# A change to a kernel

A Trainium2 kernel in Tile. Each change is traced through the code before it is run; then its result is given, and at the end why.

## The inputs

From the reference program:

~~~python
D_MODEL = 1024
BATCH = 1
SEQ = 256
DEPTH = 2
HEAD_DIM = 64
MLA_HEADS = D_MODEL // 2 // HEAD_DIM
MLA_NOPE = 64
MLA_ROPE = 32
MLA_QK = MLA_NOPE + MLA_ROPE
MLA_V = HEAD_DIM
Q_LORA = 3 * D_MODEL // 8
KV_LORA = D_MODEL // 4
ROPE_THETA = 10000.0
Q_BLOCK = 128
DIL_HEADS = D_MODEL // 2 // HEAD_DIM
DIL_HD = HEAD_DIM
DIL_PATTERNS = ((128, 1), (512, 4), (2048, 16))
DIL_Q_BLOCK = 64
N_BUCKETS = 32
MAX_DIST = 1024
MIX_WIDTH = MLA_HEADS * MLA_V + DIL_HEADS * DIL_HD
IN_SPLITS = (Q_LORA, KV_LORA, MLA_ROPE, DIL_HEADS * DIL_HD, DIL_HEADS * DIL_HD, DIL_HEADS * DIL_HD)
IN_WIDTH = sum(IN_SPLITS)
D_FF = 2816
CONV_W = 3
EPS = 1e-6
kernel_name = "hybrid_mla_dilated_convffn_encoder"
_drawn_inputs = setup_inputs
def setup_inputs(seed: int = 0) -> dict:
    key = jax.random.key(seed)
    ks = jax.random.split(key, 24)
    f32 = jnp.float32
    nrm = lambda k, shape, s: jax.random.normal(k, shape, f32) * s
    gain = lambda k, shape: 1.0 + 0.02 * jax.random.normal(k, shape, f32)
    L = DEPTH
    x = jax.random.normal(ks[0], (BATCH, SEQ, D_MODEL), f32)
    positions = jnp.arange(SEQ, dtype=jnp.int32)[None, :] + jax.random.randint(ks[1], (BATCH, 1), 0, 1024, dtype=jnp.int32)
    return {
        "x": x,
        "positions": positions,
        "rel_bias": nrm(ks[2], (N_BUCKETS, DIL_HEADS), 0.5),
        "attn_norm": gain(ks[3], (L, D_MODEL)),
        "w_in": nrm(ks[4], (L, D_MODEL, IN_WIDTH), D_MODEL ** -0.5),
        "g_cq": gain(ks[5], (L, Q_LORA)),
        "g_ckv": gain(ks[6], (L, KV_LORA)),
        "w_uq": nrm(ks[7], (L, Q_LORA, MLA_HEADS * MLA_QK), Q_LORA ** -0.5),
        "w_ukv": nrm(ks[8], (L, KV_LORA, MLA_HEADS * (MLA_NOPE + MLA_V)), KV_LORA ** -0.5),
        "g_mla_q": gain(ks[9], (L, MLA_QK)),
        "g_mla_k": gain(ks[10], (L, MLA_QK)),
        "g_dil_q": gain(ks[11], (L, DIL_HD)),
        "g_dil_k": gain(ks[12], (L, DIL_HD)),
        "w_out": nrm(ks[13], (L, MIX_WIDTH, D_MODEL), MIX_WIDTH ** -0.5),
        "ffn_norm": gain(ks[14], (L, D_MODEL)),
        "w_up": nrm(ks[15], (L, D_MODEL, 2 * D_FF), D_MODEL ** -0.5),
        "conv_w": nrm(ks[16], (L, CONV_W, 2 * D_FF), CONV_W ** -0.5),
        "conv_b": nrm(ks[17], (L, 2 * D_FF), 0.01),
        "w_down": nrm(ks[18], (L, D_FF, D_MODEL), D_FF ** -0.5),
    }
def setup_inputs(seed=0):
    import zlib
    import numpy as np
    out = dict(_drawn_inputs(seed))
    spreads = {}
    factors = {'attn_norm': 7.98,
     'g_cq': 8.0,
     'g_ckv': 8.0,
     'g_mla_q': 8.0,
     'g_mla_k': 8.0,
     'g_dil_q': 8.0,
     'g_dil_k': 8.0,
     'conv_b': 5.464,
     'ffn_norm': 3.145}
    for name, (base, spread) in spreads.items():
        noise = np.random.default_rng([zlib.crc32(name.encode()), seed]).standard_normal(out[name].shape)
        drawn = base * np.exp(spread * noise) if base else spread * noise
        out[name] = __import__('jax').numpy.asarray(drawn.astype(out[name].dtype))
    for name, factor in factors.items():
        out[name] = (out[name] * factor).astype(out[name].dtype)
    return out
~~~

## The kernel

This version passes the check below. Parts that the changes do not touch are left out, as marked.

~~~python
import math
from contextlib import ExitStack
import numpy as np
import concourse.bass as bass
import concourse.tile as tile
from concourse import mybir
from concourse._compat import with_exitstack
F32 = mybir.dt.float32
F32R = mybir.dt.float32r
I32 = mybir.dt.int32
AF = mybir.ActivationFunctionType
ALU = mybir.AluOpType
AX = mybir.AxisListType
PSUM = bass.MemoryType.PSUM
DRAM = bass.MemoryType.DRAM
P = 128
D_MODEL = 1024
SEQ = 256
DEPTH = 2
HEADS = 8
HD = 64
NOPE = 64
ROPE = 32
QK = NOPE + ROPE
Q_LORA = 384
KV_LORA = 256
D_FF = 2816
NF = D_FF // P
EPS = 1e-6
N_BUCKETS = 32
MAX_DIST = 1024
ROPE_THETA = 10000.0
PATTERNS = ((128, 1), (512, 4), (2048, 16))
W_BUFS = 8
W_SLACK = 2
LO_LAG = 2
RAW_BUFS = 3
RAW_COLS = 2048
FFN_LAG = 2
FFN_HOLD = 4
ATT_SPLIT = 15
OUT_ORDER = (4, 5, 6, 7, 0, 1, 2, 3)
O_CQ, O_CKV, O_Q, O_K, O_V = 0, 384, 672, 1184, 1696
def ffn_order():
    o = []
    for j in range(NF):
        o += [("gate", j), ("up", j)]
        if FFN_LAG <= j < NF + FFN_LAG - FFN_HOLD:
            o.append(("down", j - FFN_LAG))
    return o + [("down", j) for j in range(NF - FFN_HOLD, NF)]
FFN_AT = {u: i for i, u in enumerate(ffn_order())}
def layer_units():
    u = []
    for o in (O_Q, O_K, O_V):
        u += [("in", tuple(range(2 * i, 2 * i + 2)), o, 512) for i in range(4)]
    u += [("in", tuple(range(2 * i, 2 * i + 2)), O_CQ, 384) for i in range(4)]
    u += [("in", k, O_CKV, 288) for k in ((0, 1, 2), (3, 4, 5), (6, 7))]
    u += [("uq", (i,), 0, 768) for i in range(3)]
    u += [("ukv", (i,), 0, 1024) for i in range(2)]
    u += [("out", (i,), 0, 1024) for i in OUT_ORDER]
    for kind, j in ffn_order():
        if kind == "down":
            u.append(("down", (j,), 0, 1024))
        else:
            u.append(("up", tuple(range(8)), j * P + (D_FF if kind == "up" else 0), P))
    return u
def stream_plan():
    units = [(l, *u, len(u[1]) * u[3]) for l in range(DEPTH) for u in layer_units()]
    tiles, cur, width = [], [], 0
    for i, u in enumerate(units):
        limit = u[-1] if i < 2 else RAW_COLS
        if cur and width + u[-1] > limit:
            tiles.append((cur, width))
# ... lines 74 to 78 left out
PRM = {}
def _prm_layout():
    c = 0
    for l in range(DEPTH):
        for name, n in (("attn_norm", 8), ("ffn_norm", 8), ("g_cq", 3), ("g_ckv", 2),
                        ("conv_w", 3 * 44), ("conv_b", 44), ("g_dil_q", 1), ("g_dil_k", 1),
                        ("g_mla_q", 1), ("g_mla_k", 1), ("rope_q", 32), ("rope_k", 32)):
            PRM[name, l] = (c, c + n)
            c += n
    return c
N_PRM = _prm_layout()
# ... lines 90 to 92 left out
    half = N_BUCKETS // 2
# ... lines 94 to 104 left out
class Weights:
# ... lines 106 to 111 left out
        for t, (us, _) in enumerate(self.tiles):
# ... lines 113 to 116 left out
    def load(self):
        if self.n_load == len(self.tiles):
            return
        t = self.n_load
        cols = self.tiles[t][1]
        r = self.raw_pool.tile([P, RAW_COLS], F32, name=f"raw{t}", tag="raw")
        self.nc.sync.dma_start(r[:, :cols], bass.AP(
            tensor=self.wpk.tensor, offset=self.wpk.offset + self.offset, ap=[[cols, P], [1, cols]]))
        self.offset += P * cols
        self.raw[t] = r
        self.n_load += 1
    def split_hi(self):
        u = self.n_hi
        t, o, _ = self.where[u]
        n = self.units[u][-1]
        hi = self.w_pool.tile([P, 1024], F32R, name=f"wh{u}", tag="whi")
        self.nc.scalar.activation(hi[:, :n], self.raw[t][:, o:o + n], AF.Copy)
        self.parts[u] = [hi]
        self.n_hi += 1
    def split_lo(self):
# ... lines 137 to 139 left out
        hi = self.parts[u][0]
        lo = self.w_pool.tile([P, 1024], F32R, name=f"wl{u}", tag="wlo")
# ... lines 142 to 145 left out
        if last:
            del self.raw[t]
            self.load()
    def fill(self, most=1):
        limit = min(len(self.units), self.n_done + W_BUFS - W_SLACK)
        for _ in range(most):
            if self.n_hi < limit:
                self.split_hi()
            if self.n_lo < self.n_hi - LO_LAG:
                self.split_lo()
    def get(self, u):
        while self.n_hi <= u:
            self.split_hi()
        while self.n_lo <= u:
            self.split_lo()
        return self.parts[u]
    def done(self, u):
        assert u == self.n_done
        del self.parts[u]
        self.n_done += 1
def spread(main, side, first=0):
    out, k = [], 0
    n = len(main) - first
    for i, m in enumerate(main):
        out.append(m)
        if i >= first:
            upto = (i - first + 1) * len(side) // n
            out += side[k:upto]
            k = upto
    return out + side[k:]
@with_exitstack
def encoder(ctx: ExitStack, tc: tile.TileContext, wpk, x, prm, cst, oh, rb, pos, out):
    nc = tc.nc
    one = ctx.enter_context(tc.tile_pool(name="one", bufs=1))
    rawp = ctx.enter_context(tc.tile_pool(name="rawp", bufs=RAW_BUFS))
    wp = ctx.enter_context(tc.tile_pool(name="wp", bufs=W_BUFS))
    work = ctx.enter_context(tc.tile_pool(name="work", bufs=2))
    psa = ctx.enter_context(tc.tile_pool(name="psa", bufs=1, space=PSUM))
    dram = ctx.enter_context(tc.tile_pool(name="dram", bufs=1, space=DRAM))
    uid = [0]
    def nm(s):
        uid[0] += 1
        return f"{s}_{uid[0]}"
    def wide():
        return work.tile([P, 512], F32, name=nm("t2"), tag="t2", bufs=7)
    def mid():
        return work.tile([P, 256], F32, name=nm("t1"), tag="t1", bufs=5)
    def nat():
        return work.tile([P, 2, 512], F32, name=nm("nat"), tag="nat", bufs=5)
    def small(n, dt=F32):
        return work.tile([P, n], dt, name=nm("s"), tag=f"s{n}_{dt}", bufs=8 if n <= 32 else 2)
    def bank():
        return psa.tile([P, 512], F32, name=nm("A"), tag="A", bufs=3)
    def obank():
        return psa.tile([P, 512], F32, name=nm("O"), tag="O", bufs=1)
    def acc():
        return psa.tile([P, 512], F32, name=nm("acc"), tag="acc", bufs=4)
    def tt(o, a, b, op):
        nc.vector.tensor_tensor(out=o, in0=a, in1=b, op=op)
    def ts(o, a, s1, op0, s2=None, op1=None):
        if op1 is None:
            nc.vector.tensor_scalar(out=o, in0=a, scalar1=s1, scalar2=None, op0=op0)
        else:
            nc.vector.tensor_scalar(out=o, in0=a, scalar1=s1, scalar2=s2, op0=op0, op1=op1)
    def stt(o, a, s, b, op0, op1):
        nc.vector.scalar_tensor_tensor(out=o, in0=a, scalar=s, in1=b, op0=op0, op1=op1)
    def act(o, a, f, **kw):
        nc.scalar.activation(o, a, f, **kw)
    def ptt(o, a, b, op):
        nc.gpsimd.tensor_tensor(out=o, in0=a, in1=b, op=op)
    def pts(o, a, s1, op0, s2=None, op1=None):
        if op1 is None:
            s2, op1 = (0.0, ALU.add) if op0 == ALU.mult else (1.0, ALU.mult)
        nc.gpsimd.tensor_scalar(out=o, in0=a, scalar1=s1, scalar2=s2, op0=op0, op1=op1)
    def pstt(o, a, s, b, op0, op1):
        t = small(a.free_size())
        t = t.rearrange("p (a b) -> p a b", b=a.shape[-1]) if len(a.shape) == 3 else t
        pts(t, a, s, op0)
        ptt(o, t, b, op1)
    mm = nc.tensor.matmul
    def rsqrt(o, v, n, neg=False):
        i1, y = small(n, I32), small(n, I32)
        ts(i1, v.bitcast(I32), 1, ALU.logical_shift_right)
# ... lines 229 to 239 left out
    W = Weights(nc, wpk, rawp, wp)
    X = one.tile([P, 2, D_MODEL], F32, name="X")
    cst_s = one.tile([P, 144], F32, name="cst_s")
    prm_s = one.tile([P, N_PRM], F32, name="prm_s")
    oh_s = wide()[:N_BUCKETS + 1]
    rb_s = one.tile([N_BUCKETS + 1, HEADS], F32, name="rb_s")
    pos_s = one.tile([P, 2], I32, name="pos_s")
# ... lines 247 to 258 left out
    ones = one.tile([P, P], F32, name="ones")
    nc.vector.memset(ones, 1.0)
    def par(name, l):
        a, b = PRM[name, l]
        return prm_s[:, a:b]
    scr = dram.tile([P, HEADS, 512], F32, name="scr")
    Bn = one.tile([P, HEADS, 384], F32, name="Bn")
    def bias_rows(h):
        pt = bank()
        mm(pt, rb_s[:, h:h + 1].to_broadcast([N_BUCKETS + 1, P]), oh_s, start=True, stop=True)
        t = wide()
        nc.vector.tensor_copy(t, pt)
        nc.scalar.dma_start(scr[:, h, :], t)
    def bias_skew():
        for g in range(2):
            nc.scalar.dma_start(Bn[:, 4 * g:4 * g + 4, :], bass.AP(
                tensor=scr.tensor, offset=scr.offset + 127 + 4 * g * 512,
                ap=[[HEADS * 512 - 1, P], [512, 4], [1, 384]]))
    cosg = one.tile([P, DEPTH, 2, 2, 32], F32, name="cosg")
    sing = one.tile([P, DEPTH, 2, 2, 32], F32, name="sing")
    def rope_tables():
        posf = small(2)
        nc.gpsimd.tensor_copy(posf, pos_s)
        r = small(32)
        for t in range(2):
            pts(r[:, 16 * t:16 * t + 16], freq, posf[:, t:t + 1], ALU.mult)
        c2 = 0.001934051513671875
        c3 = 2.0 * math.pi - 6.28125 - c2
        for grain in (4096.0, 1.0, 1.0):
            k0, k = small(32), small(32)
            magic = 1.5 * 2.0 ** 23 * grain
            pts(k0, r, 1.0 / (2.0 * math.pi), ALU.mult, magic, ALU.add)
            pts(k, k0, -magic, ALU.add)
            for c in (6.28125, c2, c3):
                r2 = small(32)
                pstt(r2, k, -c, r, ALU.mult, ALU.add)
                r = r2
        rc = small(32)
        pts(rc, r, 3.1415925, ALU.min, -3.1415925, ALU.max)
        rh = small(32)
        pts(rh, rc, 0.5, ALU.mult)
        sn, sh, cs = small(32), small(32), small(32)
        act(sn, rc, AF.Sin)
        act(sh, rh, AF.Sin)
        s2 = small(32)
        ptt(s2, sh, sh, ALU.mult)
        pts(cs, s2, -2.0, ALU.mult, 1.0, ALU.add)
        c3v = cs.rearrange("p (t f) -> p t f", t=2)
        s3v = sn.rearrange("p (t f) -> p t f", t=2)
        for l in range(DEPTH):
            for i, name in enumerate(("rope_q", "rope_k")):
                g = par(name, l)
                for half in range(2):
                    gb = g[:, 16 * half:16 * half + 16].unsqueeze(1).to_broadcast([P, 2, 16])
                    sl = slice(16 * half, 16 * half + 16)
                    ptt(cosg[:, l, i, :, sl], c3v, gb, ALU.mult)
                    if half:
                        pstt(sing[:, l, i, :, sl], s3v, -1.0, gb, ALU.mult, ALU.mult)
                    else:
                        ptt(sing[:, l, i, :, sl], s3v, gb, ALU.mult)
    gqk = one.tile([P, DEPTH, 2], F32, name="gqk")
    def gain_products():
        for l in range(DEPTH):
            ptt(gqk[:, l, 0:1], par("g_mla_q", l), par("g_mla_k", l), ALU.mult)
            ptt(gqk[:, l, 1:2], par("g_dil_q", l), par("g_dil_k", l), ALU.mult)
    def split_T(src, nk, gain, hi, lo, k0, tok):
        sl = slice(tok * P, tok * P + P)
        pt = bank()
# ... lines 327 to 336 left out
    def new_xT():
        s = State()
        s.hi = work.tile([P, 8, SEQ], F32R, name=nm("xh"), tag="xh", bufs=1)
        s.lo = work.tile([P, 8, SEQ], F32R, name=nm("xl"), tag="xl", bufs=1)
        s.ss = small(4)
        return s
    def xT_part(s, gain, tok, c):
        xs = X[:, tok, 512 * c:512 * c + 512]
        split_T(xs, 4, gain[:, 4 * c:4 * c + 4], s.hi, s.lo, 4 * c, tok)
        junk = wide()
        act(junk, xs, AF.Square, accum_out=s.ss[:, 2 * c + tok:2 * c + tok + 1])
    def xT_stats(s):
        t = small(2)
        ptt(t, s.ss[:, 0:2], s.ss[:, 2:4], ALU.add)
        s.ms = work.tile([P, 2], F32, name=nm("ms"), tag="ms", bufs=2)
        s.e1 = work.tile([P, 2], F32, name=nm("e1"), tag="e1", bufs=2)
        s.r = work.tile([P, 2], F32, name=nm("r"), tag="r", bufs=2)
        pts(s.ms, t, 1.0 / D_MODEL, ALU.mult, EPS, ALU.add)
        pts(s.e1, s.ms, EPS, ALU.mult)
        rsqrt(s.r, s.ms, 2)
    def group(units, kts, lhs, accs, width, off=0, toks_outer=False, drop=True, ktot=8):
        steps = []
        def one_step(u, ks, tok):
            hi, lo = W.get(u)
            sl = slice(tok * P, tok * P + P)
            for i, k in enumerate(ks):
                rh = hi[:, i * width[0] + off:i * width[0] + off + width[1]]
                rl = lo[:, i * width[0] + off:i * width[0] + off + width[1]]
                o = accs[tok][:, :width[1]]
                mm(o, lhs.hi[:, k, sl], rh, start=k == 0, stop=False)
                mm(o, lhs.lo[:, k, sl], rh, start=False, stop=False)
                mm(o, lhs.hi[:, k, sl], rl, start=False, stop=k == ktot - 1)
        if toks_outer:
            order = [(u, t) for t in range(2) for u in range(len(units))]
        else:
            order = [(u, t) for u in range(len(units)) for t in range(2)]
        for u, t in order:
            def step(u=u, t=t):
                one_step(units[u], kts[u], t)
                if drop and t == 1:
                    W.done(units[u])
                W.fill()
            steps.append(step)
        return steps
    def run(steps):
        for s in steps:
            s()
    def attention(l, mla, prep, vtile, pairs_out):
        gcol = gqk[:, l, 0:1] if mla else gqk[:, l, 1:2]
        st = [State() for _ in range(HEADS)]
        def transposes(i):
            if mla:
                qn, kn = prep
                pt = bank()
                for t in range(2):
                    nc.tensor.transpose(pt[:QK, t * P:t * P + P], qn[:, t, i, :], ident)
# ... lines 393 to 397 left out
            elif i % 2 == 0:
                qn, kn = prep
                pt = bank()
                for t in range(2):
                    nc.tensor.transpose(pt[:, t * P:t * P + P], qn[:, t, i * HD:(i + 2) * HD], ident)
# ... lines 403 to 407 left out
                st[i].q, st[i].k = q[:HD], k[:HD]
                st[i + 1].q, st[i + 1].k = q[HD:], k[HD:]
        def scores(i):
            s = st[i]
            ps = bank()
            for t in range(2):
                mm(ps[:, t * SEQ:(t + 1) * SEQ], s.q[:, t * P:t * P + P], s.k, start=True, stop=True)
            s.p = wide()
            mn, den, rd = small(2), small(2), small(2)
            if mla:
                nc.vector.tensor_reduce(out=mn, in_=ps.rearrange("p (t k) -> p t k", t=2), axis=AX.X, op=ALU.min)
                src = ps
            else:
                for t in range(2):
                    nc.vector.tensor_tensor_reduce(
                        out=s.p[:, t * SEQ:(t + 1) * SEQ], in0=ps[:, t * SEQ:(t + 1) * SEQ],
                        in1=Bn[:, i, P - t * P:P - t * P + SEQ], op0=ALU.add, op1=ALU.min,
                        scale=1.0, scalar=3e38, accum_out=mn[:, t:t + 1])
                src = s.p
# ... lines 427 to 444 left out
        def values(i):
# ... lines 446 to 452 left out
            if i % 2:
                m = State()
                m.hi = work.tile([P, 1, SEQ], F32R, name=nm("mh"), tag="mh", bufs=6)
                m.lo = work.tile([P, 1, SEQ], F32R, name=nm("ml"), tag="ml", bufs=6)
                act(m.hi[:, 0, :], s.o[:, :SEQ], AF.Copy)
                tt(m.lo[:, 0, :], s.o[:, :SEQ], m.hi.bitcast(F32)[:, 0, :], ALU.subtract)
                pairs_out[i // 2 + (0 if mla else 4)] = m
        steps = [lambda: transposes(0)]
        for i in range(HEADS + 2):
            def a(i=i):
                if i >= 2:
                    values(i - 2)
                if i + 1 < HEADS:
                    transposes(i + 1)
            def b(i=i):
                if 1 <= i <= HEADS:
                    turn(i - 1)
                if i < HEADS:
                    scores(i)
            steps += [a, b]
        return steps
    def layer(l, sx, late):
        u0 = l * len(layer_units())
        u_q, u_k, u_v = ([u0 + 4 * g + i for i in range(4)] for g in range(3))
        u_cq = [u0 + 12 + i for i in range(4)]
        u_ckv = [u0 + 16 + i for i in range(3)]
        u_uq = [u0 + 19 + i for i in range(3)]
        u_ukv = [u0 + 22 + i for i in range(2)]
        u_out = {k: u0 + 24 + i for i, k in enumerate(OUT_ORDER)}
        u_f = u0 + 32
        k2 = [(0, 1), (2, 3), (4, 5), (6, 7)]
        def banks(box):
            box["a"] = [acc(), acc()]
        class Accs:
            def __init__(self):
                self.a = None
            def __getitem__(self, t):
                if self.a is None:
                    self.a = [acc(), acc()]
                return self.a[t]
        qd, kd, vd = nat(), nat(), nat()
        ssd = work.tile([P, 2, 2, HEADS], F32, name=nm("ssd"), tag="ssd", bufs=1)
        fd = work.tile([P, 2, 2 * HEADS], F32, name=nm("fd"), tag="fd", bufs=1)
        def head_scale(dst, f, t):
            return f[:, 8 * t:8 * t + 8].unsqueeze(2).to_broadcast([P, HEADS, dst.shape[-1]])
        def d_evac(i, dst, t, a):
            act(dst[:, t, :], a, AF.Copy)
            sq = wide()
            act(sq, a, AF.Square)
            nc.vector.tensor_reduce(out=ssd[:, i, t, :], in_=sq.rearrange("p (h d) -> p h d", h=HEADS),
                                    axis=AX.X, op=ALU.add)
        def d_factor(i):
            v = small(16)
            e64 = small(2)
            if i == 0:
                pts(e64, sx.e1, float(HD), ALU.mult)
            for t in range(2):
                vv = v[:, 8 * t:8 * t + 8]
                if i == 0:
                    pts(vv, ssd[:, i, t, :], 1.0, ALU.mult, e64[:, t:t + 1], ALU.add)
                else:
                    pts(vv, ssd[:, i, t, :], 1.0 / HD, ALU.mult, sx.e1[:, t:t + 1], ALU.add)
            rsqrt(fd[:, i, :], v, 16, neg=i == 0)
        def d_scale(i, dst, t):
            v3 = dst[:, t, :].rearrange("p (h d) -> p h d", h=HEADS)
            tt(v3, v3, head_scale(v3, fd[:, i, :], t), ALU.mult)
        a_q, a_k, a_v = Accs(), Accs(), Accs()
        g = group(u_q, k2, sx, a_q, (512, 512), toks_outer=True)
        run(spread(g[:4], late))
        g[4]()
        d_evac(0, qd, 0, a_q[0])
        run(g[5:])
        g = group(u_k, k2, sx, a_k, (512, 512))
        g[0]()
        d_evac(0, qd, 1, a_q[1])
        run(g[1:3])
        d_factor(0)
        run(g[3:5])
        d_scale(0, qd, 0)
        g[5]()
        d_scale(0, qd, 1)
        run(g[6:])
        d_evac(1, kd, 0, a_k[0])
        g = group(u_v, k2, sx, a_v, (512, 512))
        g[0]()
        d_evac(1, kd, 1, a_k[1])
        g[1]()
        d_factor(1)
        run(g[2:5])
        d_scale(1, kd, 0)
        g[5]()
        d_scale(1, kd, 1)
        run(g[6:])
        def v_evac(t):
            act(vd[:, t, :], a_v[t], AF.Copy, scale=sx.r[:, t:t + 1])
        pairs = {}
        att_d = attention(l, False, (qd, kd), vd, pairs)
        att_d[0]()
        v_evac(0)
        v_evac(1)
        cq, ckv = nat(), nat()
        ssc = work.tile([P, 8], F32, name=nm("ssc"), tag="ssc", bufs=1)
        cqT, ckvT = State(), State()
        cqT.hi = work.tile([P, 3, SEQ], F32R, name=nm("cqh"), tag="cqh", bufs=1)
        cqT.lo = work.tile([P, 3, SEQ], F32R, name=nm("cql"), tag="cql", bufs=1)
        ckvT.hi = work.tile([P, 2, SEQ], F32R, name=nm("ckh"), tag="ckh", bufs=1)
        ckvT.lo = work.tile([P, 2, SEQ], F32R, name=nm("ckl"), tag="ckl", bufs=1)
        krs = work.tile([P, 2, 32], F32, name=nm("krs"), tag="krs", bufs=1)
        qm = work.tile([P, 2, HEADS, QK], F32, name=nm("qm"), tag="qm", bufs=1)
        km = work.tile([P, 2, HEADS, QK], F32, name=nm("km"), tag="km", bufs=1)
        vbox = []
        ssq = work.tile([P, 2, HEADS], F32, name=nm("ssq"), tag="ssq", bufs=1)
        ssk = work.tile([P, 2, HEADS], F32, name=nm("ssk"), tag="ssk", bufs=1)
        rkv = work.tile([P, 2], F32, name=nm("rkv"), tag="rkv", bufs=1)
        e2 = work.tile([P, 2], F32, name=nm("e2"), tag="e2", bufs=1)
        fq = work.tile([P, 2 * HEADS], F32, name=nm("fq"), tag="fq", bufs=1)
        fk = work.tile([P, 2 * HEADS], F32, name=nm("fk"), tag="fk", bufs=1)
        kro = work.tile([P, 2, 32], F32, name=nm("kro"), tag="kro", bufs=1)
        a_cq, a_ckv = Accs(), Accs()
        def square_sum(src, n, col):
            junk = wide()
            nc.vector.tensor_tensor_reduce(out=junk[:, :n], in0=src, in1=src, op0=ALU.mult, op1=ALU.add,
                                           scale=1.0, scalar=0.0, accum_out=ssc[:, col:col + 1])
        def cq_evac(tok):
            act(cq[:, tok, :384], a_cq[tok][:, :384], AF.Copy)
            square_sum(cq[:, tok, :384], 384, tok)
        def ckv_evac(tok):
            act(ckv[:, tok, :288], a_ckv[tok][:, :288], AF.Copy)
            square_sum(ckv[:, tok, :256], 256, 2 + tok)
        def cq_turn(tok):
            split_T(cq[:, tok, :384], 3, par("g_cq", l), cqT.hi, cqT.lo, 0, tok)
        def ckv_turn(tok):
            split_T(ckv[:, tok, :256], 2, par("g_ckv", l), ckvT.hi, ckvT.lo, 0, tok)
        def kv_scalars():
            v = small(2)
            pstt(v, ssc[:, 2:4], 1.0 / KV_LORA, sx.e1, ALU.mult, ALU.add)
            rsqrt(rkv, v, 2)
            w = small(2)
            pstt(w, ssc[:, 0:2], 1.0 / Q_LORA, sx.e1, ALU.mult, ALU.add)
            pts(e2, w, QK * EPS, ALU.mult)
        def kr_scale():
            for t in range(2):
                ts(krs[:, t, :], ckv[:, t, 256:288], sx.r[:, t:t + 1], ALU.mult)
                square_sum(krs[:, t, :], 32, 4 + t)
        def uq_evac(c, t, a):
            src = a[:, :384]
            act(qm[:, t, 4 * c:4 * c + 4, :], src.rearrange("p (h d) -> p h d", h=4), AF.Copy)
            sq = wide()
            act(sq[:, :384], src, AF.Square)
            nc.vector.tensor_reduce(out=ssq[:, t, 4 * c:4 * c + 4],
                                    in_=sq[:, :384].rearrange("p (h d) -> p h d", h=4), axis=AX.X, op=ALU.add)
        def ukv_evac(c, t, a):
            src = a.rearrange("p (h d) -> p h d", h=4)
            act(km[:, t, 4 * c:4 * c + 4, :NOPE], src[:, :, :NOPE], AF.Copy, scale=rkv[:, t:t + 1])
            sq = wide()
            sv = sq[:, :256].rearrange("p (h d) -> p h d", h=4)
            act(sv, src[:, :, :NOPE], AF.Square, scale=rkv[:, t:t + 1])
            if not vbox:
                vbox.append(nat())
            ts(vbox[0][:, t, 256 * c:256 * c + 256].rearrange("p (h d) -> p h d", h=4), src[:, :, NOPE:],
               rkv[:, t:t + 1], ALU.mult)
            nc.vector.tensor_reduce(out=ssk[:, t, 4 * c:4 * c + 4], in_=sv, axis=AX.X, op=ALU.add)
        def q_factor():
            v = small(16)
            for t in range(2):
                pts(v[:, 8 * t:8 * t + 8], ssq[:, t, :], 1.0, ALU.mult, e2[:, t:t + 1], ALU.add)
            rsqrt(fq, v, 16, neg=True)
        def q_scale(t):
            tt(qm[:, t], qm[:, t], head_scale(qm[:, t], fq, t), ALU.mult)
        def q_rope(t):
            a, b = mid(), mid()
            a3, b3 = (z.rearrange("p (h d) -> p h d", h=HEADS) for z in (a, b))
            src = qm[:, t, :, NOPE:]
            tt(a3, src, cosg[:, l, 0, t, :].unsqueeze(1).to_broadcast([P, HEADS, ROPE]), ALU.mult)
            tt(b3, src, sing[:, l, 0, t, :].unsqueeze(1).to_broadcast([P, HEADS, ROPE]), ALU.mult)
            tt(src[:, :, :16], a3[:, :, :16], b3[:, :, 16:], ALU.add)
            tt(src[:, :, 16:], a3[:, :, 16:], b3[:, :, :16], ALU.add)
        def k_rope():
            a, b = small(64), small(64)
            a3, b3 = (z.rearrange("p (t d) -> p t d", t=2) for z in (a, b))
            ptt(a3, krs, cosg[:, l, 1], ALU.mult)
            ptt(b3, krs, sing[:, l, 1], ALU.mult)
            ptt(kro[:, :, :16], a3[:, :, :16], b3[:, :, 16:], ALU.add)
            ptt(kro[:, :, 16:], a3[:, :, 16:], b3[:, :, :16], ALU.add)
        def k_factor():
            v, w = small(16), small(16)
            for t in range(2):
                pts(v[:, 8 * t:8 * t + 8], ssk[:, t, :], 1.0, ALU.mult, ssc[:, 4 + t:5 + t], ALU.add)
            pts(w, v, 1.0 / QK, ALU.mult, EPS, ALU.add)
            rsqrt(fk, w, 16)
        def k_scale(t):
            tt(km[:, t, :, :NOPE], km[:, t, :, :NOPE], head_scale(km[:, t, :, :NOPE], fk, t), ALU.mult)
            tt(km[:, t, :, NOPE:], kro[:, t, :].unsqueeze(1).to_broadcast([P, HEADS, ROPE]),
               head_scale(km[:, t, :, NOPE:], fk, t), ALU.mult)
        def then(step, *more):
            def f():
                step()
                for m in more:
                    m()
            return f
        g1 = group(u_cq, k2, sx, a_cq, (384, 384))
        g2 = group(u_ckv, [(0, 1, 2), (3, 4, 5), (6, 7)], sx, a_ckv, (288, 288))
        a_uq = [Accs(), Accs()]
        a_kv = [Accs(), Accs()]
        g3 = [group(u_uq, [(0,), (1,), (2,)], cqT, a_uq[c], (768, 384), off=384 * c, drop=c == 1, ktot=3)
              for c in range(2)]
        g4 = [group(u_ukv, [(0,), (1,)], ckvT, a_kv[c], (1024, 512), off=512 * c, drop=c == 1, ktot=2)
              for c in range(2)]
        main = g1[:7] + [then(lambda: cq_evac(0), g1[7])]
        main += [then(lambda: cq_evac(1), g2[0]), then(g2[1], lambda: cq_turn(0)), then(g2[2], lambda: cq_turn(1)),
                 g2[3], g2[4], then(lambda: ckv_evac(0), g2[5])]
        main += [then(lambda: ckv_evac(1), g3[0][0]), then(g3[0][1], kv_scalars, lambda: ckv_turn(0)),
                 then(g3[0][2], kr_scale, lambda: ckv_turn(1)), g3[0][3], g3[0][4],
                 then(lambda: uq_evac(0, 0, a_uq[0][0]), g3[0][5])]
        main += [then(lambda: uq_evac(0, 1, a_uq[0][1]), g3[1][0]), then(g3[1][1], k_rope)] + g3[1][2:5]
        main += [then(lambda: uq_evac(1, 0, a_uq[1][0]), g3[1][5])]
        main += [then(lambda: uq_evac(1, 1, a_uq[1][1]), g4[0][0], q_factor), g4[0][1], g4[0][2],
                 then(lambda: ukv_evac(0, 0, a_kv[0][0]), g4[0][3], lambda: q_scale(0))]
        main += [then(lambda: ukv_evac(0, 1, a_kv[0][1]), g4[1][0], lambda: q_scale(1)),
                 then(g4[1][1], lambda: q_rope(0)), then(g4[1][2], lambda: q_rope(1)),
                 then(lambda: ukv_evac(1, 0, a_kv[1][0]), g4[1][3])]
        run(spread(main, att_d[1:ATT_SPLIT]))
        ukv_evac(1, 1, a_kv[1][1])
        accs = [[acc(), acc()], [acc(), acc()]]
        started = set()
        def out_mm(k, t, c, final=False):
            hi, lo = W.get(u_out[k])
            p = pairs[k]
            sl = slice(t * P, t * P + P)
            cs = slice(512 * c, 512 * c + 512)
            mm(accs[t][c], p.hi[:, 0, sl], hi[:, cs], start=(t, c) not in started, stop=False)
            started.add((t, c))
            mm(accs[t][c], p.lo[:, 0, sl], hi[:, cs], start=False, stop=False)
            mm(accs[t][c], p.hi[:, 0, sl], lo[:, cs], start=False, stop=final)
        def out_steps(k):
            def step(t, c):
                out_mm(k, t, c)
                if t == 1 and c == 1:
                    W.done(u_out[k])
                W.fill()
            return [lambda t=t, c=c: step(t, c) for t in range(2) for c in range(2)]
        m4, m5 = out_steps(4), out_steps(5)
        m4[0] = then(m4[0], k_factor)
        m4[3] = then(m4[3], lambda: k_scale(0))
        m5[0] = then(m5[0], lambda: k_scale(1))
        run(spread(m4 + m5, att_d[ATT_SPLIT:]))
        att_m = attention(l, True, (qm, km), vbox[0], pairs)
        att_m[0]()
        run(spread(out_steps(6) + out_steps(7) + out_steps(0) + out_steps(1), att_m[1:19]))
        m2 = out_steps(2)
        att_m[19]()
        run(m2[:2])
        att_m[20]()
        run(m2[2:])
        for a in att_m[21:]:
            a()
        sf = new_xT()
        gf = par("ffn_norm", l)
        for t in range(2):
            for c in range(2):
                out_mm(3, t, c, final=True)
                xs = X[:, t, 512 * c:512 * c + 512]
                tt(xs, accs[t][c], xs, ALU.add)
                if (t, c) != (0, 0):
                    tp, cp = (t, 0) if c else (t - 1, 1)
                    xT_part(sf, gf, tp, cp)
        W.done(u_out[3])
        xT_part(sf, gf, 1, 1)
        r2b = work.tile([P, SEQ], F32, name=nm("r2b"), tag="r2b", bufs=1)
        def ffn_scale():
            xT_stats(sf)
            ob = obank()
            dg = mid()
            for t in range(2):
                ts(dg[:, t * P:t * P + P], ident, sf.r[:, t:t + 1], ALU.mult)
            mm(ob[:, :SEQ], ones, dg, start=True, stop=True)
            act(r2b, ob[:, :SEQ], AF.Copy)
        gates = {}
        cw, cb = par("conv_w", l), par("conv_b", l)
        def up(j):
            pu = bank()
            for half in range(2):
                u = u_f + FFN_AT[("gate", "up")[half], j]
                hi, lo = W.get(u)
                o = pu[:, half * SEQ:(half + 1) * SEQ]
                for k in range(8):
                    ks = slice(k * P, k * P + P)
                    mm(o, hi[:, ks], sf.hi[:, k, :], start=k == 0, stop=False)
                    mm(o, hi[:, ks], sf.lo[:, k, :], start=False, stop=False)
                    mm(o, lo[:, ks], sf.hi[:, k, :], start=False, stop=k == 7)
                W.done(u)
            return pu
        def gate(j, pu):
            s, y = wide(), wide()
            tt(s.rearrange("p (g t) -> p g t", g=2), pu.rearrange("p (g t) -> p g t", g=2),
               r2b.unsqueeze(1).to_broadcast([P, 2, SEQ]), ALU.mult)
            for g in range(2):
                b = j + NF * g
                act(y[:, g * SEQ:(g + 1) * SEQ], s[:, g * SEQ:(g + 1) * SEQ], AF.Identity,
                    scale=cw[:, 44 + b:45 + b], bias=cb[:, b:b + 1])
            W.fill(2)
            for g in range(2):
                b = j + NF * g
                yg, sg = y[:, g * SEQ:(g + 1) * SEQ], s[:, g * SEQ:(g + 1) * SEQ]
                stt(yg[:, 1:], sg[:, :SEQ - 1], cw[:, b:b + 1], yg[:, 1:], ALU.mult, ALU.add)
                stt(yg[:, :SEQ - 1], sg[:, 1:], cw[:, 88 + b:89 + b], yg[:, :SEQ - 1], ALU.mult, ALU.add)
            sl, gt = mid(), mid()
            act(sl, y[:, :SEQ], AF.Silu)
            W.fill(2)
            tt(gt, sl, y[:, SEQ:], ALU.mult)
            m = State()
            m.hi = work.tile([P, 1, SEQ], F32R, name=nm("mh"), tag="mh", bufs=6)
            m.lo = work.tile([P, 1, SEQ], F32R, name=nm("ml"), tag="ml", bufs=6)
            act(m.hi[:, 0, :], gt, AF.Copy)
            W.fill(2)
            tt(m.lo[:, 0, :], gt, m.hi.bitcast(F32)[:, 0, :], ALU.subtract)
            gates[j] = m
        box = {}
        def down_mm(j, t, c):
            hi, lo = W.get(u_f + FFN_AT["down", j])
            m = gates[j]
            sl = slice(t * P, t * P + P)
            cs = slice(512 * c, 512 * c + 512)
            o = box["a"][t][c]
            mm(o, m.hi[:, 0, sl], hi[:, cs], start=j == 0, stop=False)
            mm(o, m.lo[:, 0, sl], hi[:, cs], start=False, stop=False)
            mm(o, m.hi[:, 0, sl], lo[:, cs], start=False, stop=j == NF - 1)
        def down(j):
            for t in range(2):
                for c in range(2):
                    down_mm(j, t, c)
            W.done(u_f + FFN_AT["down", j])
# ... lines 785 to 797 left out
        def finish(t, c):
            xs = X[:, t, 512 * c:512 * c + 512]
            tt(xs, box["a"][t][c], xs, ALU.add)
            if last:
                nc.sync.dma_start(out[t * P:t * P + P, 512 * c:512 * c + 512], xs)
        order = [(j, 0, c) for j in held[:-1] for c in range(2)]
        order += [(j, 1, 0) for j in held[:-1]] + [(held[-1], 0, 0), (held[-1], 0, 1)]
        order += [(held[-1], 1, 0)] + [(j, 1, 1) for j in held]
        for n, (j, t, c) in enumerate(order):
            down_mm(j, t, c)
            if j == held[-1]:
                finish(t, c)
            if (t, c) == (1, 1):
                W.done(u_f + FFN_AT["down", j])
            if not last:
                if (j, t, c) in ((held[0], 1, 1), (held[1], 1, 1)):
                    xT_part(sx_next, gn, 0, j - held[0])
                W.fill()
        if last:
            return None, []
        return sx_next, [lambda: xT_part(sx_next, gn, 1, 0), lambda: xT_part(sx_next, gn, 1, 1),
                         lambda: xT_stats(sx_next)]
    for h in range(HEADS):
        bias_rows(h)
    s0 = new_xT()
    W.split_hi()
    for t in range(2):
        for c in range(2):
            xT_part(s0, par("attn_norm", 0), t, c)
    W.fill(9)
    gain_products()
    xT_stats(s0)
    rope_tables()
    bias_skew()
    late = []
    for l in range(DEPTH):
        s0, late = layer(l, s0, late)
def host_layout(inputs):
    f = {k: np.asarray(v) for k, v in inputs.items()}
    units, tiles = stream_plan()
    src = {"in": "w_in", "uq": "w_uq", "ukv": "w_ukv", "out": "w_out", "up": "w_up", "down": "w_down"}
    blocks = []
    for us, cols in tiles:
        parts = []
        for u in us:
            l, name, kts, c0, n, _ = units[u]
            w = f[src[name]][l]
            w = w.reshape(-1, P, w.shape[-1])[list(kts)][:, :, c0:c0 + n]
            parts.append(np.transpose(w, (1, 0, 2)).reshape(P, -1))
        blocks.append(np.concatenate(parts, axis=1).reshape(-1))
    prm = np.ones((P, N_PRM), np.float32)
    for l in range(DEPTH):
        def put(name, a):
            c0, c1 = PRM[name, l]
            prm[:a.shape[0], c0:c1] = a
        for name in ("attn_norm", "ffn_norm", "g_cq", "g_ckv", "conv_b"):
            put(name, f[name][l].reshape(-1, P).T)
        put("conv_w", f["conv_w"][l].reshape(-1, P).T)
        for name in ("g_dil_q", "g_dil_k"):
            put(name, np.concatenate([f[name][l]] * 2)[:, None])
        for name, r in (("g_mla_q", "rope_q"), ("g_mla_k", "rope_k")):
            put(name, f[name][l][:NOPE, None])
            put(r, np.broadcast_to(f[name][l][None, NOPE:], (P, ROPE)))
    half = ROPE // 2
    freq = (ROPE_THETA ** (-np.arange(half) / half)).astype(np.float32)
    cst = np.concatenate([np.eye(P, dtype=np.float32), np.broadcast_to(freq, (P, half))], axis=1)
    rb = np.concatenate([f["rel_bias"], np.ones((1, HEADS), np.float32)], axis=0)
    return {
        "wpk": np.concatenate(blocks),
        "x": np.ascontiguousarray(f["x"][0]),
        "prm": prm,
        "cst": np.ascontiguousarray(cst),
        "oh": offset_tables(),
        "rb": np.ascontiguousarray(rb),
        "pos": np.ascontiguousarray(f["positions"].reshape(2, P).T),
    }
def kernel(**inputs):
# ... lines 875 to 878 left out
    args = [nc.dram_tensor(k, v.shape, mybir.dt.from_np(v.dtype), kind="ExternalInput").ap()
            for k, v in arrays.items()]
    args.append(nc.dram_tensor("out_0_dram", (SEQ, D_MODEL), mybir.dt.float32, kind="ExternalOutput").ap())
# ... lines 882 to 886 left out
~~~

## The check

Each version is built for the chip and then run in the instruction-level simulator with its race detector on. The run must end, and the outputs must be finite and agree with the reference within bounds. A version can fail by a data race, a semaphore race, a deadlock, NaN or inf, wrong values, a read of memory that it has not written, or a refusal by the build. The simulator fills memory that was never written with NaN and refuses most reads of bytes that still belong to an earlier tile. Tile gives a tile its slot at its first write; tiles of one tag take their slots in the order in which the code first writes them, while other ready work may be reordered; a deadlock over slots is found when the kernel is built. The race detector takes semaphore waits and drains, with what follows from them, as order. Queue order serves between TensorE's matmuls and transposes, except in the row-tile case below; on another engine it does not order a compute instruction's write after an earlier compute instruction's read, whatever the distance. It also counts as data races, when nothing orders them, two engines on one PSUM bank and 32-partition quadrant, reads included; two matmuls from different row tiles of one tiling mode into one bank and quadrant; and two Pool instructions in which different Q7 cores both read or both write the same 16 partitions, the cores being counted from each operand's start partition. A wait on an engine's compute instruction covers its earlier compute instructions. Most reads of SBUF or PSUM bytes last written under another tensor's name are refused, padding included.

## Change 1, to the kernel above

~~~diff
--- before.py
+++ after.py
@@ -38,7 +38,7 @@
 RAW_COLS = 2048
 FFN_LAG = 2
 FFN_HOLD = 4
-ATT_SPLIT = 15
+V_STEPS = 8
 OUT_ORDER = (4, 5, 6, 7, 0, 1, 2, 3)
 O_CQ, O_CKV, O_Q, O_K, O_V = 0, 384, 672, 1184, 1696
 def ffn_order():
@@ -51,12 +51,12 @@
 FFN_AT = {u: i for i, u in enumerate(ffn_order())}
 def layer_units():
     u = []
-    for o in (O_Q, O_K, O_V):
-        u += [("in", tuple(range(2 * i, 2 * i + 2)), o, 512) for i in range(4)]
-    u += [("in", tuple(range(2 * i, 2 * i + 2)), O_CQ, 384) for i in range(4)]
+    for o, n in ((O_Q, 512), (O_CQ, 384), (O_K, 512)):
+        u += [("in", tuple(range(2 * i, 2 * i + 2)), o, n) for i in range(4)]
     u += [("in", k, O_CKV, 288) for k in ((0, 1, 2), (3, 4, 5), (6, 7))]
     u += [("uq", (i,), 0, 768) for i in range(3)]
     u += [("ukv", (i,), 0, 1024) for i in range(2)]
+    u += [("in", tuple(range(2 * i, 2 * i + 2)), O_V, 512) for i in range(4)]
     u += [("out", (i,), 0, 1024) for i in OUT_ORDER]
     for kind, j in ffn_order():
         if kind == "down":
@@ -381,6 +381,7 @@
     def run(steps):
         for s in steps:
             s()
+    last_scores = [None]
     def attention(l, mla, prep, vtile, pairs_out):
         gcol = gqk[:, l, 0:1] if mla else gqk[:, l, 1:2]
         st = [State() for _ in range(HEADS)]
@@ -411,7 +412,8 @@
             s = st[i]
             ps = bank()
             for t in range(2):
-                mm(ps[:, t * SEQ:(t + 1) * SEQ], s.q[:, t * P:t * P + P], s.k, start=True, stop=True)
+                last_scores[0] = mm(ps[:, t * SEQ:(t + 1) * SEQ], s.q[:, t * P:t * P + P], s.k,
+                                    start=True, stop=True).ins
             s.p = wide()
             mn, den, rd = small(2), small(2), small(2)
             if mla:
@@ -473,11 +475,11 @@
         return steps
     def layer(l, sx, late):
         u0 = l * len(layer_units())
-        u_q, u_k, u_v = ([u0 + 4 * g + i for i in range(4)] for g in range(3))
-        u_cq = [u0 + 12 + i for i in range(4)]
-        u_ckv = [u0 + 16 + i for i in range(3)]
-        u_uq = [u0 + 19 + i for i in range(3)]
-        u_ukv = [u0 + 22 + i for i in range(2)]
+        u_q, u_cq, u_k = ([u0 + 4 * g + i for i in range(4)] for g in range(3))
+        u_ckv = [u0 + 12 + i for i in range(3)]
+        u_uq = [u0 + 15 + i for i in range(3)]
+        u_ukv = [u0 + 18 + i for i in range(2)]
+        u_v = [u0 + 20 + i for i in range(4)]
         u_out = {k: u0 + 24 + i for i, k in enumerate(OUT_ORDER)}
         u_f = u0 + 32
         k2 = [(0, 1), (2, 3), (4, 5), (6, 7)]
@@ -517,39 +519,9 @@
             v3 = dst[:, t, :].rearrange("p (h d) -> p h d", h=HEADS)
             tt(v3, v3, head_scale(v3, fd[:, i, :], t), ALU.mult)
         a_q, a_k, a_v = Accs(), Accs(), Accs()
-        g = group(u_q, k2, sx, a_q, (512, 512), toks_outer=True)
-        run(spread(g[:4], late))
-        g[4]()
-        d_evac(0, qd, 0, a_q[0])
-        run(g[5:])
-        g = group(u_k, k2, sx, a_k, (512, 512))
-        g[0]()
-        d_evac(0, qd, 1, a_q[1])
-        run(g[1:3])
-        d_factor(0)
-        run(g[3:5])
-        d_scale(0, qd, 0)
-        g[5]()
-        d_scale(0, qd, 1)
-        run(g[6:])
-        d_evac(1, kd, 0, a_k[0])
-        g = group(u_v, k2, sx, a_v, (512, 512))
-        g[0]()
-        d_evac(1, kd, 1, a_k[1])
-        g[1]()
-        d_factor(1)
-        run(g[2:5])
-        d_scale(1, kd, 0)
-        g[5]()
-        d_scale(1, kd, 1)
-        run(g[6:])
         def v_evac(t):
             act(vd[:, t, :], a_v[t], AF.Copy, scale=sx.r[:, t:t + 1])
         pairs = {}
-        att_d = attention(l, False, (qd, kd), vd, pairs)
-        att_d[0]()
-        v_evac(0)
-        v_evac(1)
         cq, ckv = nat(), nat()
         ssc = work.tile([P, 8], F32, name=nm("ssc"), tag="ssc", bufs=1)
         cqT, ckvT = State(), State()
@@ -650,29 +622,90 @@
                 for m in more:
                     m()
             return f
-        g1 = group(u_cq, k2, sx, a_cq, (384, 384))
-        g2 = group(u_ckv, [(0, 1, 2), (3, 4, 5), (6, 7)], sx, a_ckv, (288, 288))
+        gq = group(u_q, k2, sx, a_q, (512, 512), toks_outer=True)
+        gc = group(u_cq, k2, sx, a_cq, (384, 384))
+        gk = group(u_k, k2, sx, a_k, (512, 512))
+        gl = group(u_ckv, [(0, 1, 2), (3, 4, 5), (6, 7)], sx, a_ckv, (288, 288))
+        gv = group(u_v, k2, sx, a_v, (512, 512))
         a_uq = [Accs(), Accs()]
         a_kv = [Accs(), Accs()]
-        g3 = [group(u_uq, [(0,), (1,), (2,)], cqT, a_uq[c], (768, 384), off=384 * c, drop=c == 1, ktot=3)
+        gu = [group(u_uq, [(0,), (1,), (2,)], cqT, a_uq[c], (768, 384), off=384 * c, drop=c == 1, ktot=3)
               for c in range(2)]
-        g4 = [group(u_ukv, [(0,), (1,)], ckvT, a_kv[c], (1024, 512), off=512 * c, drop=c == 1, ktot=2)
+        gw = [group(u_ukv, [(0,), (1,)], ckvT, a_kv[c], (1024, 512), off=512 * c, drop=c == 1, ktot=2)
               for c in range(2)]
-        main = g1[:7] + [then(lambda: cq_evac(0), g1[7])]
-        main += [then(lambda: cq_evac(1), g2[0]), then(g2[1], lambda: cq_turn(0)), then(g2[2], lambda: cq_turn(1)),
-                 g2[3], g2[4], then(lambda: ckv_evac(0), g2[5])]
-        main += [then(lambda: ckv_evac(1), g3[0][0]), then(g3[0][1], kv_scalars, lambda: ckv_turn(0)),
-                 then(g3[0][2], kr_scale, lambda: ckv_turn(1)), g3[0][3], g3[0][4],
-                 then(lambda: uq_evac(0, 0, a_uq[0][0]), g3[0][5])]
-        main += [then(lambda: uq_evac(0, 1, a_uq[0][1]), g3[1][0]), then(g3[1][1], k_rope)] + g3[1][2:5]
-        main += [then(lambda: uq_evac(1, 0, a_uq[1][0]), g3[1][5])]
-        main += [then(lambda: uq_evac(1, 1, a_uq[1][1]), g4[0][0], q_factor), g4[0][1], g4[0][2],
-                 then(lambda: ukv_evac(0, 0, a_kv[0][0]), g4[0][3], lambda: q_scale(0))]
-        main += [then(lambda: ukv_evac(0, 1, a_kv[0][1]), g4[1][0], lambda: q_scale(1)),
-                 then(g4[1][1], lambda: q_rope(0)), then(g4[1][2], lambda: q_rope(1)),
-                 then(lambda: ukv_evac(1, 0, a_kv[1][0]), g4[1][3])]
-        run(spread(main, att_d[1:ATT_SPLIT]))
+        run(spread(gq[:4], late))
+        gq[4]()
+        d_evac(0, qd, 0, a_q[0])
+        run(gq[5:])
+        gc[0]()
+        d_evac(0, qd, 1, a_q[1])
+        gc[1]()
+        d_factor(0)
+        run(gc[2:4])
+        d_scale(0, qd, 0)
+        gc[4]()
+        d_scale(0, qd, 1)
+        run(gc[5:7])
+        cq_evac(0)
+        gc[7]()
+        gk[0]()
+        cq_evac(1)
+        gk[1]()
+        cq_turn(0)
+        gk[2]()
+        cq_turn(1)
+        run(gk[3:7])
+        d_evac(1, kd, 0, a_k[0])
+        gk[7]()
+        gl[0]()
+        d_evac(1, kd, 1, a_k[1])
+        gl[1]()
+        d_factor(1)
+        run(gl[2:4])
+        d_scale(1, kd, 0)
+        gl[4]()
+        d_scale(1, kd, 1)
+        ckv_evac(0)
+        gl[5]()
+        ckv_evac(1)
+        gu[0][0]()
+        ckv_turn(0)
+        gu[0][1]()
+        ckv_turn(1)
+        kv_scalars()
+        kr_scale()
+        run(gu[0][2:5])
+        uq_evac(0, 0, a_uq[0][0])
+        gu[0][5]()
+        uq_evac(0, 1, a_uq[0][1])
+        k_rope()
+        run(gu[1][:5])
+        uq_evac(1, 0, a_uq[1][0])
+        gu[1][5]()
+        uq_evac(1, 1, a_uq[1][1])
+        run(gw[0][:2])
+        q_factor()
+        gw[0][2]()
+        ukv_evac(0, 0, a_kv[0][0])
+        gw[0][3]()
+        ukv_evac(0, 1, a_kv[0][1])
+        gw[1][0]()
+        q_scale(0)
+        gw[1][1]()
+        q_scale(1)
+        gw[1][2]()
+        ukv_evac(1, 0, a_kv[1][0])
+        q_rope(0)
+        gw[1][3]()
         ukv_evac(1, 1, a_kv[1][1])
+        q_rope(1)
+        att_d = attention(l, False, (qd, kd), vd, pairs)
+        gv[2] = then(gv[2], k_factor)
+        gv[4] = then(gv[4], lambda: k_scale(0))
+        gv[5] = then(gv[5], lambda: k_scale(1))
+        gv[6] = then(gv[6], lambda: v_evac(0))
+        gv[7] = then(gv[7], lambda: v_evac(1))
+        run(spread(gv, att_d[:V_STEPS]))
         accs = [[acc(), acc()], [acc(), acc()]]
         started = set()
         def out_mm(k, t, c, final=False):
@@ -691,32 +724,31 @@
                     W.done(u_out[k])
                 W.fill()
             return [lambda t=t, c=c: step(t, c) for t in range(2) for c in range(2)]
-        m4, m5 = out_steps(4), out_steps(5)
-        m4[0] = then(m4[0], k_factor)
-        m4[3] = then(m4[3], lambda: k_scale(0))
-        m5[0] = then(m5[0], lambda: k_scale(1))
-        run(spread(m4 + m5, att_d[ATT_SPLIT:]))
         att_m = attention(l, True, (qm, km), vbox[0], pairs)
-        att_m[0]()
-        run(spread(out_steps(6) + out_steps(7) + out_steps(0) + out_steps(1), att_m[1:19]))
-        m2 = out_steps(2)
-        att_m[19]()
-        run(m2[:2])
-        att_m[20]()
-        run(m2[2:])
-        for a in att_m[21:]:
-            a()
+        run(spread(out_steps(4) + out_steps(5), att_d[V_STEPS:] + att_m[:1]))
+        run(spread(out_steps(6) + out_steps(7) + out_steps(0), att_m[1:]))
         sf = new_xT()
         gf = par("ffn_norm", l)
-        for t in range(2):
-            for c in range(2):
-                out_mm(3, t, c, final=True)
-                xs = X[:, t, 512 * c:512 * c + 512]
-                tt(xs, accs[t][c], xs, ALU.add)
-                if (t, c) != (0, 0):
-                    tp, cp = (t, 0) if c else (t - 1, 1)
-                    xT_part(sf, gf, tp, cp)
+        with tc.issue_after(last_scores[0]):
+            run(out_steps(1))
+            for t in range(2):
+                out_mm(2, t, 0)
+        W.fill()
+        def out_end(t, c):
+            out_mm(3, t, c, final=True)
+            xs = X[:, t, 512 * c:512 * c + 512]
+            tt(xs, accs[t][c], xs, ALU.add)
+        out_end(0, 0)
+        out_end(1, 0)
+        out_mm(2, 0, 1)
+        out_mm(2, 1, 1)
+        W.done(u_out[2])
+        xT_part(sf, gf, 0, 0)
+        xT_part(sf, gf, 1, 0)
+        out_end(0, 1)
+        out_end(1, 1)
         W.done(u_out[3])
+        xT_part(sf, gf, 0, 1)
         xT_part(sf, gf, 1, 1)
         r2b = work.tile([P, SEQ], F32, name=nm("r2b"), tag="r2b", bufs=1)
         def ffn_scale():
@@ -731,16 +763,20 @@
         cw, cb = par("conv_w", l), par("conv_b", l)
         def up(j):
             pu = bank()
-            for half in range(2):
-                u = u_f + FFN_AT[("gate", "up")[half], j]
-                hi, lo = W.get(u)
+            us = [u_f + FFN_AT[kind, j] for kind in ("gate", "up")]
+            order = [(half, range(8)) for half in range(2)]
+            if j == 0:
+                order = [(half, range(q, q + 4)) for q in (0, 4) for half in range(2)]
+            for half, ks in order:
+                hi, lo = W.get(us[half])
                 o = pu[:, half * SEQ:(half + 1) * SEQ]
-                for k in range(8):
-                    ks = slice(k * P, k * P + P)
-                    mm(o, hi[:, ks], sf.hi[:, k, :], start=k == 0, stop=False)
-                    mm(o, hi[:, ks], sf.lo[:, k, :], start=False, stop=False)
-                    mm(o, lo[:, ks], sf.hi[:, k, :], start=False, stop=k == 7)
-                W.done(u)
+                for k in ks:
+                    kp = slice(k * P, k * P + P)
+                    mm(o, hi[:, kp], sf.hi[:, k, :], start=k == 0, stop=False)
+                    mm(o, hi[:, kp], sf.lo[:, k, :], start=False, stop=False)
+                    mm(o, lo[:, kp], sf.hi[:, k, :], start=False, stop=k == 7)
+                if ks[-1] == 7:
+                    W.done(us[half])
             return pu
         def gate(j, pu):
             s, y = wide(), wide()
@@ -817,8 +853,6 @@
             return None, []
         return sx_next, [lambda: xT_part(sx_next, gn, 1, 0), lambda: xT_part(sx_next, gn, 1, 1),
                          lambda: xT_stats(sx_next)]
-    for h in range(HEADS):
-        bias_rows(h)
     s0 = new_xT()
     W.split_hi()
     for t in range(2):
@@ -827,9 +861,7 @@
     W.fill(9)
     gain_products()
     xT_stats(s0)
-    rope_tables()
-    bias_skew()
-    late = []
+    late = [lambda h=h: bias_rows(h) for h in range(HEADS)] + [bias_skew, rope_tables]
     for l in range(DEPTH):
         s0, late = layer(l, s0, late)
 def host_layout(inputs):
~~~

### Trace

1. The diff, in order.
- `ATT_SPLIT` becomes `V_STEPS = 8`.
- `layer_units` reorders weights to q, cq, k, ckv, uq, ukv, v, out; the unit indices in `layer` follow.
- `scores` stores the last matmul's `.ins` in `last_scores`.
- The q/k/v prologue is removed, with its `att_d[0]()`, `v_evac(0)` and `v_evac(1)`.
- A straight-line projection sequence replaces `main`. It touches `acc` banks, `nat` tiles and the statistics tiles. `v_evac` is attached to `gv[6]` and `gv[7]`.
- `att_d` is interleaved with `gv`, then with out-projection units 4 and 5, followed by `att_m`.
- The out projection's tail is reordered under `tc.issue_after`.
- `up(0)` interleaves its two halves over k, in one PSUM bank.
- `bias_rows`, `bias_skew` and `rope_tables` move into `late`.

2. Do the weight units match? Offsets are q 0–3, cq 4–7, k 8–11, ckv 12–14, uq 15–17, ukv 18–19, v 20–23, out 24–31. The new `layer_units` gives 4+4+4+3+3+2+4 = 24 before `out`. `W.done` asserts `u == self.n_done`. With `toks_outer=True`, q drops at its four t=1 steps in order; cq, k and ckv follow. uq drops in `gu[1]` and ukv in `gw[1]`, then v, then out 4, 5, 6, 7, 0, 1, 2, 3. The order closes.

3. Do the deferred bias and rope steps precede their readers? `late` has 8 + 1 + 1 = 10 entries. `spread(gq[:4], late)` emits side entries up to 2, 5, 7 and 10, so all ten are traced before `gq[4]`. `Bn` is first read in dilated `scores` and `cosg` in `k_rope`, both later. Closed. `oh_s` is one of seven `wide` slots. Before `late` in layer 0, four `xT_part` calls take four more wides, and the left-out lines around the loads and in `split_T` may use others. Each `bias_rows` takes one, and the last reader of `oh_s` is the eighth. Eight new wides after 1 + 4 reach past seven slots, but they may reuse the finished `junk` tiles if slots come from a free pool. The printed lines expose no certain cycle.

4. Who writes `vd` before the first dilated value product? The only writer is `act(vd[:, t, :], a_v[t], AF.Copy, scale=sx.r[:, t:t + 1])` in `v_evac`. Its two calls are now `gv[6] = then(gv[6], lambda: v_evac(0))` and `gv[7] = then(gv[7], lambda: v_evac(1))`.

The main list has 8 steps (four units by two tokens), and `att_d[:V_STEPS]` has 8 steps. In `spread`, `upto = (i - first + 1) * len(side) // n` is `(i + 1) * 8 // 8`, or i + 1. Exactly one attention step follows each projection step:
- `gv[0]`, then `att_d[0]`: `transposes(0)`.
- `gv[1]`, then `att_d[1]`: a(0), `transposes(1)`.
- `gv[2]`, then `att_d[2]`: b(0), `scores(0)`.
- `gv[3]`, then `att_d[3]`: a(1), `transposes(2)`.
- `gv[4]`, then `att_d[4]`: b(1), `turn(0)` and `scores(1)`.
- `gv[5]`, then `att_d[5]`: a(2), `values(0)` and `transposes(3)`.
- `gv[6]` with `v_evac(0)`, then `att_d[6]`: b(2), `turn(1)` and `scores(2)`.
- `gv[7]` with `v_evac(1)`, then `att_d[7]`: a(3), `values(1)` and `transposes(4)`.

So `values(0)` is traced before either half of `vd` has been written.

5. Might the read of `vtile` sit somewhere later? The body of `values` is partly left out. The printed parts of `attention` show `vtile` only as a parameter, and the value operand must be consumed to produce `s.o`, which `values` reads when it forms `m.hi`. The functions called with head 0's index are `transposes(0)` at index 0, `scores(0)` at 2, `turn(0)` at 4 and `values(0)` at 5. Every one is traced before `gv[6]`. Head 0's read of `vd` therefore precedes `v_evac` whichever left-out line of these holds it.

Could a dependency delay that read? A dependency arises on writes already traced. The later `v_evac` write would be ordered after this earlier read, not before it. The tile also takes its slot at its first write, which has not come when the read is recorded. In layer 0 there is no earlier writing of this `vd`; in layer 1 a fresh `nat()` is made. The bytes under that name are unwritten, or belong to an earlier `nat` tile. This is a read before the first write, on every schedule.

For comparison, the removed block ran `v_evac(0)` and `v_evac(1)` right after `att_d[0]()`, ahead of `values(0)`. That order is what the removal lost.

6. `nat` slots: first-write order is now qd, cq, kd, ckv, vbox, vd, with five buffers. The sixth, vd, can use cq's slot, free after `cq_turn(1)`, if slots come from a free pool. No cycle is evident from that alone.

7. Accumulator banks: four `acc` slots. `a_q`, `a_cq`, `a_k`, `a_ckv`, the uq and ukv pairs and `a_v` are consumed in pairs, each evacuated about when the next pair but one begins. For example, `a_k` starts after both q evacuations, and `a_ckv` starts at `gl[0]` after both cq evacuations. The final four `accs` come after `a_v`. Closed.

8. MLA order: `k_factor` after `gv[2]`, with ssk complete at `ukv_evac(1, 1)`; `k_scale(0)` and `k_scale(1)` after `gv[4]` and `gv[5]`; `att_m[0]` follows `att_d`. `q_rope(1)` precedes it. In the tail, `pairs[1]` and `pairs[2]` exist once `att_m[1:]` has run. `out_end(0, 0)` and `out_end(1, 0)` need unit 2 at c=0, done inside `issue_after`; c=1 is done before `out_end(0, 1)`. Each bank's last matmul is unit 3. Closed.

9. Is `up(0)` still a correct accumulation? `order` becomes half 0 with k 0–3, half 1 with k 0–3, half 0 with k 4–7, half 1 with k 4–7. Both halves lie in one 2 KiB bank: columns 0–255 and 256–511 of `pu`. The half-1 matmul at k=0 has `start=True`. The Trainium skill's PSUM page says that such a first matmul clears written bits over the entire bank in the quadrants it writes, not only its own columns. At half 0, k=4, `start=False` finds columns 0–255 clear and overwrites the sum of k 0–3. Half 1 is intact, since no start follows. So on a chip the gate half of block 0 loses half its contraction, silently: wrong finite values in 128 of 2816 channels. This is a second real fault, and the simulator follows those bits.

10. Ranking. Step 4's fault occurs in layer 0's dilated attention, before any FFN, and does not depend on schedule. Step 9's fault shows only if execution reaches layer 0's FFN. The unwritten `vd` read comes first. Its kind is a read of never-written memory. The forecast is that failure.

Verdict before the run: it reads memory that it has not written, or goes out of bounds (chance of passing: 2 in 100).

### Result

The version read memory that it had not written, or went out of bounds.

~~~text
RuntimeError: Attempt to read data for sbuf tensor nat_33_203 (id: 59) accessed memory that's potentially conflicting with
  - nat_36_206 (line 194, id: 62)
~~~

## Trying a fix

Step 4 found this fault: by creation order `nat_33_203` is layer 0's `vd`, and `nat_36_206` is `cq`, whose bytes it meets. `values(0)` must follow `v_evac(1)`, while `pairs[4]` must still precede `out_steps(4)`. Step 9's fault in `up(0)` is mended too.

~~~diff
--- before.py
+++ after.py
@@ -706,5 +706,5 @@
         gv[6] = then(gv[6], lambda: v_evac(0))
         gv[7] = then(gv[7], lambda: v_evac(1))
-        run(spread(gv, att_d[:V_STEPS]))
+        run(spread(gv, att_d[:V_STEPS - 3]) + att_d[V_STEPS - 3:V_STEPS])
         accs = [[acc(), acc()], [acc(), acc()]]
         started = set()
@@ -768,4 +768,5 @@
             if j == 0:
                 order = [(half, range(q, q + 4)) for q in (0, 4) for half in range(2)]
+                nc.vector.memset(pu[:, SEQ:], 0.0)
             for half, ks in order:
                 hi, lo = W.get(us[half])
@@ -773,5 +774,5 @@
                 for k in ks:
                     kp = slice(k * P, k * P + P)
-                    mm(o, hi[:, kp], sf.hi[:, k, :], start=k == 0, stop=False)
+                    mm(o, hi[:, kp], sf.hi[:, k, :], start=k == 0 and (j > 0 or half == 0), stop=False)
                     mm(o, hi[:, kp], sf.lo[:, k, :], start=False, stop=False)
                     mm(o, lo[:, kp], sf.hi[:, k, :], start=False, stop=k == 7)
~~~

Steps 0 to 3 of `att_d` stay among `gv`; steps 4 to 7 follow both `v_evac` calls and still create `pairs[4]`. In `up(0)` only half 0 clears the bank's bits, so its partial sum survives; half 1 starts on zeroed columns, right whether it adds or overwrites. The new Vector write shares the bank with TensorE, and Tile must order the two. Slots of `nat` and `wide`, and left-out lines, remain the smaller risk. Chance of passing: 80 in 100.

The patched version stopped with an error in the simulator.

~~~text
RuntimeError: I-1782: start=False matmul into A_409_1744 outside an open accumulation group in that PSUM bank (none started, already stopped, or the data belongs to another group): missing start=True?
~~~

### A second try, on top of the first

The `vd` fault is gone: the run no longer stops at a `nat` read. The first patch fell short in `up(0)`. The message names a matmul with `start=False` into `A_409_1744`, a tile of tag `A` as `bank()` makes, outside an open group. With `j == 0`, half 1 at k = 0 was given `start=False`, so half 0's was the bank's only start; half 0's `stop=True` at k = 7 comes before half 1's k 4–7, and `memset(pu[:, SEQ:], 0.0)` starts no group. So columns 256 to 511 had no start of their own, and half 0's group was already stopped when half 1 went on to k = 4. Restoring `start=True` there would bring back step 9's fault, because it clears the whole bank's bits while half 0 is unfinished. A repair in which both halves start must let each half start its own group without touching the other's. Two banks for block 0 do this and keep the interleave; `gate` then reads each half from its own bank.

~~~diff
--- before.py
+++ after.py
@@ -764,15 +764,15 @@
         def up(j):
             pu = bank()
+            pu = [pu[:, :SEQ], pu[:, SEQ:] if j else bank()[:, :SEQ]]
             us = [u_f + FFN_AT[kind, j] for kind in ("gate", "up")]
             order = [(half, range(8)) for half in range(2)]
             if j == 0:
                 order = [(half, range(q, q + 4)) for q in (0, 4) for half in range(2)]
-                nc.vector.memset(pu[:, SEQ:], 0.0)
             for half, ks in order:
                 hi, lo = W.get(us[half])
-                o = pu[:, half * SEQ:(half + 1) * SEQ]
+                o = pu[half]
                 for k in ks:
                     kp = slice(k * P, k * P + P)
-                    mm(o, hi[:, kp], sf.hi[:, k, :], start=k == 0 and (j > 0 or half == 0), stop=False)
+                    mm(o, hi[:, kp], sf.hi[:, k, :], start=k == 0, stop=False)
                     mm(o, hi[:, kp], sf.lo[:, k, :], start=False, stop=False)
                     mm(o, lo[:, kp], sf.hi[:, k, :], start=False, stop=k == 7)
@@ -782,6 +782,6 @@
         def gate(j, pu):
             s, y = wide(), wide()
-            tt(s.rearrange("p (g t) -> p g t", g=2), pu.rearrange("p (g t) -> p g t", g=2),
-               r2b.unsqueeze(1).to_broadcast([P, 2, SEQ]), ALU.mult)
+            for g in range(2):
+                tt(s[:, g * SEQ:(g + 1) * SEQ], pu[g], r2b, ALU.mult)
             for g in range(2):
                 b = j + NF * g
~~~

Block 0's halves start in separate banks, so neither clears the other's bits and every later matmul finds its group open. Other blocks keep one bank and run half 0 to its end first. Block 0 now holds two of the three `A` slots, leaving one for `up(1)`; that suffices if the left-out loop runs at most one block ahead and only hands `pu` to `gate`. Those left-out lines are the main risk. Chance of passing: 84 in 100.

The patched version passed the check.

The run confirms that the patched version passes; it was not run on a chip. The patch cures both faults. It gives up the overlap of `att_d[4]` to `att_d[6]` with `gv`, takes a second `A` slot for block 0, and splits `gate`'s first multiply for all blocks. The try's "must let each half start its own group" does not rest on what a chip needs. By the PSUM rule named below, half 0's start clears the bits of columns 256 to 511 as well, so the first try's half 1, over zeros and with no start of its own, would sum correctly on a chip (not run). Its slot forecast leaned on left-out lines.

## Why change 1 failed

The check refuses most reads of bytes that still belong to an earlier tile, this one among them, and Tile can order a read only after writes already traced. The old code ran both `v_evac` calls after `att_d[0]` and ahead of every `values` step. The consuming line inside `values` is left out; the step order and the tile names point to it.

A chip would be harmed too: by program order the value product would use leftover bytes in place of V (not run).

The second fault has its rule in the Trainium skill's PSUM page: a group's first matmul clears the written bits of its whole bank in the quadrants it writes, so two groups open there at once cannot both start that way. The old `up` ran half 0 to k = 7 before half 1 started. No run reached the two interleaved groups with both starts in one bank. The first try's run showed a further rule of the simulator: a matmul with `start=False` like this kernel's must fall in an open group, one not already stopped.

The trace in hindsight. The forecast was right, by the right cause. Step 4 decided it, and its recount holds. Step 5 could not see the line that reads `vtile`, but its argument covered every function called with head 0's index. The message also confirms step 6's guess that `vd` can take the slot of `cq`.

Step 7 is false at "each evacuated about when the next pair but one begins". The q pair is evacuated before and after `gc[0]`, and the cq pair around `gc[7]` and `gk[0]`, that is, as the next pair begins.

Step 9's second fault follows from the Trainium skill's PSUM page, but no run showed it as wrong values: the first run stopped earlier, and the first try had already changed the start of half 1. That try's run was refused over a `start=False` matmul outside an open group.

To carry over. When a tile's only writer is moved into a list that is interleaved with its consumers, expand the interleave by index and check that the first consuming step comes after every write it needs. When two accumulation groups are interleaved, check that neither one's start falls in a PSUM bank and 32-partition quadrant where the other is still open; the simulator also wants each matmul without a start, if it is like this kernel's, to fall in an open group.
